# A change to a kernel

A Trainium2 kernel in Tile. Each change is traced through the code before it is run; then its result is given, and at the end why.

## The inputs

From the reference program:

~~~python
D_MODEL = 1024
BATCH = 1
SEQ = 512
DEPTH = 2
N_META = 16
MIX_WIDTH = D_MODEL
FOX_WIDTH = MIX_WIDTH // 2
RET_WIDTH = MIX_WIDTH - FOX_WIDTH
FOX_HEAD_DIM = 64
FOX_HEADS = FOX_WIDTH // FOX_HEAD_DIM
RET_HEADS = 4
RET_HEAD_DIM = RET_WIDTH // RET_HEADS
D_FF = -(-8 * D_MODEL // (3 * 256)) * 256
BLOCK_Q = 128
RET_CHUNK = 128
ROPE_BASE = 10000.0
EPS = 1e-6
FGATE_BIAS_MEAN = 3.0
RET_LOG_GAMMA = tuple(math.log(1.0 - 2.0 ** (-5 - h)) for h in range(RET_HEADS))
IN_SIZES = (FOX_WIDTH, FOX_WIDTH, FOX_WIDTH, FOX_HEADS, RET_WIDTH, RET_WIDTH, RET_WIDTH, RET_WIDTH)
IN_COLS = sum(IN_SIZES)
SPLIT_POINTS = tuple(int(v) for v in np.cumsum(IN_SIZES)[:-1])
kernel_name = "hymba_fox_retnet_hybrid"
_drawn_inputs = setup_inputs
def setup_inputs(seed: int = 0) -> dict:
    key = jax.random.key(seed)
    ks = jax.random.split(key, 12)
    f32 = jnp.float32
    x = jax.random.normal(ks[0], (BATCH, SEQ, D_MODEL), f32)
    meta_tokens = jax.random.normal(ks[1], (N_META, D_MODEL), f32)
    attn_norm = 1.0 + 0.02 * jax.random.normal(ks[2], (DEPTH, D_MODEL), f32)
    w_in = jax.random.normal(ks[3], (DEPTH, D_MODEL, IN_COLS), f32) * D_MODEL ** -0.5
    b_fgate = FGATE_BIAS_MEAN + 0.5 * jax.random.normal(ks[4], (DEPTH, FOX_HEADS), f32)
    ret_gn = 1.0 + 0.02 * jax.random.normal(ks[5], (DEPTH, RET_WIDTH), f32)
    w_out = jax.random.normal(ks[6], (DEPTH, MIX_WIDTH, D_MODEL), f32) * MIX_WIDTH ** -0.5
    ffn_norm = 1.0 + 0.02 * jax.random.normal(ks[7], (DEPTH, D_MODEL), f32)
    w_gate = jax.random.normal(ks[8], (DEPTH, D_MODEL, D_FF), f32) * D_MODEL ** -0.5
    w_up = jax.random.normal(ks[9], (DEPTH, D_MODEL, D_FF), f32) * D_MODEL ** -0.5
    w_down = jax.random.normal(ks[10], (DEPTH, D_FF, D_MODEL), f32) * D_FF ** -0.5
    final_norm = 1.0 + 0.02 * jax.random.normal(ks[11], (D_MODEL,), f32)
    return {"x": x, "meta_tokens": meta_tokens, "attn_norm": attn_norm, "w_in": w_in,
            "b_fgate": b_fgate, "ret_gn": ret_gn, "w_out": w_out, "ffn_norm": ffn_norm,
            "w_gate": w_gate, "w_up": w_up, "w_down": w_down, "final_norm": final_norm}
def setup_inputs(seed=0):
    import zlib
    import numpy as np
    out = dict(_drawn_inputs(seed))
    spreads = {}
    factors = {'ret_gn': 4.224, 'ffn_norm': 2.727, 'final_norm': 2.824}
    for name, (base, spread) in spreads.items():
        noise = np.random.default_rng([zlib.crc32(name.encode()), seed]).standard_normal(out[name].shape)
        drawn = base * np.exp(spread * noise) if base else spread * noise
        out[name] = __import__('jax').numpy.asarray(drawn.astype(out[name].dtype))
    for name, factor in factors.items():
        out[name] = (out[name] * factor).astype(out[name].dtype)
    return out
~~~

## The kernel

This version passes the check below. Parts that the changes do not touch are left out, as marked.

~~~python
import math
from contextlib import ExitStack
import numpy as np
import concourse.bass as bass
import concourse.tile as tile
from concourse import mybir
from concourse._compat import with_exitstack
F32 = mybir.dt.float32
F32R = mybir.dt.float32r
AF = mybir.ActivationFunctionType
ALU = mybir.AluOpType
D = 1024
NK = D // 128
SEQ = 512
META = 16
T = SEQ + META
DEPTH = 2
FH = 8
FP = FH // 2
RH = 4
DFF = 2816
NF = DFF // 128
ROUNDS = ((0, 3), (3, 7), (7, 11), (11, 15), (15, 19), (19, 22))
PLAIN = 2
HB = NK // 2
EPS = 1e-6
NBLK = SEQ // 128
TP = 128 * (NBLK + 1)
GAMMA = tuple(1.0 - 2.0 ** (-5 - h) for h in range(RH))
NEG = -1.0e30
HALF = T // 2
PSTEP = 416
@with_exitstack
def hybrid_kernel(ctx, tc, x_t, w_in, w_fl, w_out, w_gate, w_up, w_down, vecs, b_fg, rope, decay, mask, ident, out_t):
    nc = tc.nc
    const = ctx.enter_context(tc.tile_pool(name="const", bufs=1))
    state = ctx.enter_context(tc.tile_pool(name="state", bufs=1))
    wp = ctx.enter_context(tc.tile_pool(name="wp", bufs=2))
    tmp = ctx.enter_context(tc.tile_pool(name="tmp", bufs=2))
    psd = ctx.enter_context(tc.tile_pool(name="psd", bufs=2, space=bass.MemoryType.PSUM))
    psa = ctx.enter_context(tc.tile_pool(name="psa", bufs=4, space=bass.MemoryType.PSUM))
    h = [state.tile([128, T], F32, name=f"h{k}") for k in range(NK)]
    idt = const.tile([128, 128], F32, name="idt")
    msk = const.tile([128, T], F32, name="msk")
    pick = const.tile([32 + FH, FH], F32, name="pick")
    vec = const.tile([128, vecs.shape[1]], F32, name="vec")
    nc.scalar.dma_start(vec, vecs)
    bfg = const.tile([FH, DEPTH], F32, name="bfg")
    ones = const.tile([128, 128], F32R, name="ones")
    nc.vector.memset(ones.bitcast(F32), 1.0)
    wide = tmp.tile([128, T], F32R, name="wide", tag="sg", bufs=1)[:, 0:512]
    nc.vector.memset(wide.bitcast(F32), 1.0)
    epsc = const.tile([128, 1], F32, name="epsc")
    nc.vector.memset(epsc, EPS)
    onec = const.tile([128, 1], F32, name="onec")
    nc.vector.memset(onec, 1.0)
    nc.gpsimd.memset(msk[:, 0:T - 128], 0.0)
    p_tiles, t_tiles, pm_tiles, v_tiles, end_tiles, q_tiles, k_tiles, f_tiles = [], [], [], [], [], [], [], []
    rot = {"pm": 0}
    phase = {}
    def enter(name):
        if phase:
            phase["cm"].__exit__(None, None, None)
            phase.clear()
        if name:
            phase["cm"] = tc.tile_pool(name=name, bufs=1, reuse_waits="tile")
            phase[name] = phase["cm"].__enter__()
    def enter_att(l):
        enter("att")
        q_tiles[:] = [phase["att"].tile([128, T], F32R, name=f"qo{s}") for s in range(2)]
        k_tiles[:] = [phase["att"].tile([128, T], F32R, name=f"kc{s}") for s in range(2)]
        f_tiles[:] = [phase["att"].tile([32 + FH, T], F32R, name="fs")]
# ... lines 73 to 77 left out
        p_tiles[:] = [phase["att"].tile([128, PSTEP * NBLK + 128], F32, name="pr")]
        zero(l, ends(p_tiles[0])[96:128, :, META:2 * META])
        v_tiles[:] = [phase["att"].tile([128, TP], F32, name=f"pd{i}") for i in range(2)]
        for t in v_tiles:
            zero(l, t[:, T:TP])
        t_tiles[:] = [phase["att"].tile([128, NBLK + 1, T], F32R, name=f"pt{i}") for i in "hl"]
# ... lines 84 to 87 left out
        pm_tiles[:] = [phase["att"].tile([32, 32], F32, name=f"pm{i}") for i in range(2)] if l == 0 else []
        for t in pm_tiles:
            zero(l, t)
        end_tiles[:] = [phase["att"].tile([128, META], F32R, name=f"re{i}") for i in range(2)]
        for t in end_tiles:
            zero(l, t.bitcast(F32))
    def ends(t):
        return t.rearrange("p (n c) -> p n c", c=2 * META)[:, 4::(PSTEP + 128) // (2 * META)]
    def corners(t):
        return t.rearrange("p j c -> p (j c)").rearrange("p (n c) -> p n c", c=META)[:, ::(T + 128) // META]
    def repeat(vt, c0, n, at):
        nc.scalar.copy(vt[:, at:at + 32 * n].rearrange("p (n c) -> p n c", c=32)[:, :, 0:META],
                       vt[:, c0:c0 + META].unsqueeze(1).broadcast_to([128, n, META]))
    def zero(l, t):
        nc.gpsimd.memset(t, 0.0)
    def take(lst, key):
        t = lst[rot[key] % len(lst)]
        rot[key] += 1
        return t
    def sv(t, real, p0=0, p1=128):
        if real:
            return t[p0:p1, META:T]
        return t[p0:p1, 0:T].rearrange("p (a b) -> p a b", a=2)
    def pv(ps, real, p0=0, p1=128):
        if real:
            return ps[p0:p1, 0, 0:SEQ]
        return ps[p0:p1, :, 0:HALF]
    def pieces(real):
        if real:
            return [(META, T)]
        return [(0, HALF), (HALF, T)]
    def vcol(c):
        return vec[:, c:c + 1]
    def split(hi, lo, src, pinned=False):
        pin(nc.scalar.copy(hi, src), pinned)
        pin(nc.vector.tensor_sub(lo, src, hi.bitcast(F32)), pinned)
    jobs = []
    later = set()
    def fetch(j):
        job = jobs[j]
        if "load" in job:
            job["load"]()
        elif "raw" not in job:
            n = job["src"].shape[1]
            job["raw"] = wp.tile([128, NK, 128], F32, name="raw", tag="raw", bufs=3)
            if j > 1:
                nc.sync.dma_start(job["raw"], job["src"]) if n == NK else \
                    nc.sync.dma_start(job["raw"][:, 0:n], job["src"])
    def wring(tag):
        pool = phase["ffn"] if tag[0] == "f" else wp
        return pool.tile([128, NK, 128], F32R, name=tag, tag=tag, bufs=2 if tag[0] == "f" else 3)
    def convert(j, upto=NK, pinned=False):
        if j >= len(jobs):
            return
        job = jobs[j]
        fetch(j)
        if "make" in job:
            if "w" not in job:
                n = job["n"]
                hi, lo = (wring(job["ring"] + p) for p in ("whi", "wlo"))
# ... lines 148 to 150 left out
        n = job["src"].shape[1]
        if "w" not in job:
            job["w"] = job["own"]() if job["own"] else \
                [(NK, *[wring(i) for i in ("whi", "wlo")])]
            job["split"] = 0
        sub = nc.gpsimd.tensor_sub if job["pool"] else nc.vector.tensor_sub
        while job["split"] < min(n, upto):
            c0 = job["split"]
            c1 = min(n, c0 + (2 if j < 2 and c0 < 4 else 4))
            size, hi, lo = job["w"][c0 // job["w"][0][0]]
            o = c0 % size
# ... lines 162 to 167 left out
            job["split"] = c1
    def dense_steps(src, parts, pool=False, banks=False, ahead=(1, 4), own=None, wait=None, far=False):
        j = len(jobs)
        jobs.append({"src": src, "pool": pool, "own": own})
        def chunk(k0, k, n, xs, cols, ps, done):
            def go():
                convert(j)
                if k == 0:
                    t = [psum_a() for _ in cols] if banks else psum()
                    ps.append(t)
                    ps.append(t if banks else [t[:, b] for b in range(2)])
                size = jobs[j]["w"][0][0]
                _, hi, lo = jobs[j]["w"][(k0 + k) // size]
                wk = (k0 + k) % size
                xh, xl = xs(k)
                for i, (w, x) in enumerate(((hi, xh), (hi, xl), (lo, xh))):
                    for b, (c0, c1) in enumerate(cols):
                        nc.tensor.matmul(ps[1][b][:, 0:c1 - c0], w[:, wk, :], x[:, c0:c1],
                                         start=(k == 0 and i == 0), stop=(k == n - 1 and i == 2))
                if k == n - 1:
                    done(ps[0]) if wait is None else wait.append((ps[0], done))
                for half, at_step in enumerate(ahead):
                    if k0 + k == at_step:
                        convert(j + 1, 4 * half + 4)
                        if far:
                            convert(j + 2, 4 * half + 4)
            return go
        steps = []
        for k0, xs, n, cols, done in parts:
            ps = []
            steps += [chunk(k0, k, n, xs, cols, ps, done) for k in range(n)]
        return steps
    def run(steps):
        for f in steps:
            f()
    def late(f):
        later.add(f)
        return f
    def spread(steps, a, b):
        d = (b - a) / max(len(steps) - 1, 1)
        return [(a + (i + (0.8 if f in later else 0)) * d, f) for i, f in enumerate(steps)]
    def merge(base, *placed):
        todo = sorted((p for group in placed for p in group), key=lambda p: p[0])
        out = []
        for i, f in enumerate(base):
            while todo and todo[0][0] <= i:
                out.append(todo.pop(0)[1])
            out.append(f)
        return out + [f for _, f in todo]
    def psum():
        return psd.tile([128, 2, 512], F32, name="psd", tag="psd")
    def psum_a():
        return psa.tile([128, 512], F32, name="psa", tag="psa")
# ... lines 221 to 223 left out
    def tt(name, dt=F32):
        tag, bufs = tags[name]
        return tmp.tile([128, T], dt, name=name, tag=tag, bufs=bufs)
    def at(tag, dt=F32R, shape=(128, T), bufs=None):
        return phase["att"].tile(list(shape), dt, name=tag, tag=tag, bufs=bufs)
    def fft(tag, dt=F32R, shape=(128, T), bufs=None):
        return phase["ffn"].tile(list(shape), dt, name=tag, tag=tag, bufs=bufs)
    def col_parts(src, cols, pinned=False):
        c_all = slice(cols[0][0], cols[-1][1])
        sh = tt("sqh", F32R)
        sl = tt("sql", F32R)
        split(sh[:, c_all], sl[:, c_all], src[:, c_all], pinned)
        return sh, sl
    def first_rounding(st):
        c = slice(0, T)
        sh, sl = st["parts"] = tt("sqh", F32R), tt("sql", F32R)
        st["rounding"] = pin(nc.scalar.copy(sh[:, c], st["acc"][:, c])).ins
        pin(nc.vector.tensor_sub(sl[:, c], st["acc"][:, c], sh[:, c].bitcast(F32)))
    def col_rstd(parts, n, cols, rname, pinned=False, aside=False):
        c_all = slice(cols[0][0], cols[-1][1])
        views = [psum_a()[:, 0:c1 - c0] for c0, c1 in cols]
# ... lines 245 to 263 left out
    RSC = -1.0 / (2.0 * D)
    FULL = ((0, HALF), (HALF, T))
    REAL = ((META, T),)
    def pin(f, pinned=True):
        if pinned:
            tc.keep_in_program_order(f)
        return f
    def scale_split(st, gcol, cols, then=None):
        c = slice(cols[0][0], cols[-1][1])
        st["x"] = []
        for k in range(NK):
            xh = state.tile([128, T], F32R, name=f"xh{k}", tag=f"xh{k}")
            xl = state.tile([128, T], F32R, name=f"xl{k}", tag=f"xl{k}")
# ... lines 277 to 282 left out
            if then and k in then:
                then[k]()
    def squares(st, cols, pinned=False, att=True):
        c = slice(cols[0][0], cols[-1][1])
        acc = tt("ss")
# ... lines 288 to 302 left out
        with ExitStack() if att else tc.high_priority():
            st["parts"] = col_parts(acc, cols)
    def rstd(st, cols, rname="R", pinned=False):
        st["R"] = col_rstd(st["parts"], D, cols, rname, pinned)
    def mix_tile(i):
        return at(f"mxh{i}"), at(f"mxl{i}")
    V_ATTN, V_FFN, V_FIN, V_GN = 0, 2 * NK, 4 * NK, 5 * NK
    ROWS = ((0, 64), (64, 128))
    def load_gates(l, st):
        st["wfr"] = wp.tile([128, NK, FH], F32, name="wfr", tag="wfr", bufs=1)
        nc.sync.dma_start(st["wfr"], w_fl[l])
    def gate_weights(l, st, pinned=False):
        st["wf"] = [at(f"mx{p}2", shape=(128, HB, 128)) for p in "hl"]
        for i, wf in enumerate(st["wf"]):
            nc.gpsimd.memset(wf.bitcast(F32), 0.0)
            split(wf[:, :, 0:FH], wf[:, :, 32:32 + FH], st["wfr"][:, HB * i:HB * i + HB], pinned)
# ... lines 319 to 341 left out
    def forget_sums(l, st):
        z = st["z"]
        z2 = tt("z2")[0:FH]
        with ExitStack() if l else tc.high_priority():
            nc.vector.scalar_tensor_tensor(z, z, RSC, st["R"][0:FH, :], ALU.mult, ALU.mult)
            nc.scalar.activation(z2, z, AF.Abs, bias=bfg[:, l:l + 1])
            nc.scalar.activation(z2, z2, AF.Exp, scale=-1.0)
            nc.scalar.activation(z2, z2, AF.Ln, bias=onec[0:FH])
            nc.vector.tensor_scalar(z, z, bfg[:, l:l + 1], 0.0, ALU.add, ALU.min)
            nc.vector.tensor_tensor_scan(z2, z2, z, 0.0, ALU.add, ALU.subtract)
            nc.scalar.copy(f_tiles[0][0:FH], z2)
            nc.vector.tensor_sub(f_tiles[0][32:32 + FH], z2, f_tiles[0][0:FH].bitcast(F32))
    LOGS = "natural_log_exp_and_others"
    ROOTS = "abs_reciprocal_sqrt_and_small"
    def silu(t, then=None):
        nc.scalar.activation(t, t, AF.Silu)
        if then:
            tc.keep_in_program_order(nc.scalar.preload_act_table_set(then))
    def transpose_into(src, offs):
        out = []
        for j0 in range(0, len(offs), 4):
            grp = offs[j0:j0 + 4]
            ps = psum_a()
            for j, o in enumerate(grp):
                nc.tensor.transpose(ps[:, 128 * j:128 * j + 128], src[:, o:o + 128], idt)
            out.append((j0, len(grp), ps[:, 0:128 * len(grp)].rearrange("p (j q) -> p j q", j=len(grp))))
        return out
    def fox_dense(l, g, ly, real, st):
        QC = REAL if real else FULL
# ... lines 371 to 406 left out
        def v_done(ps):
            vt = v_tiles[0]
            for t, (c0, c1) in zip(ps, FULL):
                nc.vector.scalar_tensor_tensor(vt[:, c0:c1], t[:, 0:c1 - c0], RSC, ly["R"][:, c0:c1],
                                               ALU.mult, ALU.mult)
            repeat(vt, SEQ, 1, SEQ + 32)
            if not real:
                repeat(vt, 0, 2, SEQ + 64)
            st["vt"] = vt
        def own():
            return [(HB, *[at(f"mx{p}{i}", shape=(128, HB, 128)) for p in "hl"]) for i in range(2)]
        return [dense_steps(w_in[l, 3 * g + i], [(0, lambda k: ly["x"][k], NK, c, f)], g > 0 or (i == 2 and not first), i == 2,
                            ((), (6, 6))[i] if first and i < 2 else (1, 4), own if first and i == 2 else None, ly["wait"] if first and i < 2 else None)
                for i, (c, f) in enumerate(((QC, q_done), (FULL, k_done), (FULL, v_done)))]
    def fox_steps(g, st, ly, real):
# ... lines 422 to 424 left out
        def values():
            st["v"] = [at(f"vv{s}", shape=(128, 5, 128)) for s in range(2)]
            for j0, n, p3 in transpose_into(st["vt"], KOFF):
                for s in range(2):
                    v = st["v"][s][:, j0:j0 + n]
                    a0, a1 = ROWS[s]
                    b0, b1 = ROWS[1 - s]
                    nc.scalar.copy(v[:, :, a0:a1], p3[:, :, a0:a1])
                    nc.vector.tensor_sub(v[:, :, b0:b1], p3[:, :, a0:a1], v[:, :, a0:a1].bitcast(F32))
            st["mt"] = at("mixt", F32)
        def span(b):
            nq = META if b < 0 else 128
            nk = META if b < 0 else META + 128 * (b + 1)
            return nq, nk, (0 if b < 0 else META + 128 * b)
        def scores(s, b):
# ... lines 440 to 445 left out
            for c0, c1 in segs:
# ... lines 447 to 450 left out
                nm = tmp.tile([128, 1], F32, name="nmax", tag="nmax", bufs=6)
# ... lines 452 to 458 left out
            if b < 0:
                rsum = tmp.tile([META, 1], F32, name="rsum", tag="rsum", bufs=4)
            else:
                if (s, b) == (0, 0):
                    st["sums"] = tmp.tile([128, NBLK, 2], F32, name="sums", tag="sums")
# ... lines 464 to 477 left out
        def normalise():
            if "open" in info:
                pr, rs = info.pop("open")
                nc.vector.reciprocal(rs, rs)
                nc.vector.tensor_scalar_mul(pr, pr, rs)
# ... lines 483 to 528 left out
        steps = []
        n = len(todo)
        lag = 3
        for i in range(n + lag):
# ... lines 533 to 536 left out
            if i >= lag:
# ... lines 538 to 540 left out
                steps.append(lambda a=(s, b): turn(*a))
        steps.append(lambda: product(1))
        cut = len(steps) - lag - 1
        return steps[:cut], steps[cut:]
    KOFF = (0, 128, 256, 384, SEQ)
    KLEN = (128, 128, 128, 128, META)
    def ret_dense(l, hd, ly, real, st, which, other):
        QC = REAL if real else FULL
        def rope_done(nm, rl):
            def go(ps):
                xsw = tt("xsw")
                nc.scalar.copy(sv(xsw, rl, 0, 64), pv(ps, rl, 64, 128))
                nc.scalar.copy(sv(xsw, rl, 64, 128), pv(ps, rl, 0, 64))
                nc.vector.tensor_mul(sv(xsw, rl), sv(xsw, rl), sv(ly["sr"], rl))
                t1 = tt("tq")
                nc.vector.tensor_mul(sv(t1, rl), pv(ps, rl), sv(ly["cr"], rl))
                nc.vector.tensor_add(sv(t1, rl), sv(t1, rl), sv(xsw, rl))
                th = at(nm + "h")
                tl = at(nm + "l")
                split(sv(th, rl), sv(tl, rl), sv(t1, rl))
                st[nm] = (th, tl)
            return go
        def v_done(ps):
            vr = v_tiles[1]
            nc.vector.scalar_tensor_tensor(sv(vr, False), pv(ps, False), RSC, sv(ly["R"], False), ALU.mult, ALU.mult)
            repeat(vr, SEQ, 2, SEQ + 32)
            st["vr"] = vr
        def g_done(ps):
            sg = tt("sg")
            nc.vector.scalar_tensor_tensor(sv(sg, real), pv(ps, real), RSC, sv(ly["R"], real), ALU.mult, ALU.mult)
            st["sg"] = sg
            if hd > 1:
                with tc.issue_after(other["rounded"]) if hd == 2 else ExitStack():
                    silu(sv(sg, real), LOGS)
                return
            u, v = sv(tt("ge"), real), sv(at("gr", F32), real)
            x = sv(sg, real)
            nc.vector.tensor_scalar_max(u, x, -80.0)
            nc.scalar.activation(u, u, AF.Exp, scale=-1.0)
            nc.scalar.activation(v, u, AF.Ln, bias=onec)
            nc.scalar.activation(v, v, AF.Exp, scale=-1.0)
            st["open"] = u, v, x
        base = 3 * FP + 4 * hd
        job = {"q": (0, QC, rope_done("rq", real)), "k": (1, FULL, rope_done("rk", False)),
               "v": (2, FULL, v_done), "g": (3, QC, g_done)}
        return sum([dense_steps(w_in[l, base + job[c][0]], [(0, lambda k: ly["x"][k], NK, job[c][1], job[c][2])], True)
                    for c in which], [])
    def ret_steps(l, hd, st, real):
        QC = REAL if real else FULL
        qlo = META if real else 0
        kept = {}
        def values():
            vh = at("rvh", shape=(128, 5, 128))
            vl = at("rvl", shape=(128, 5, 128))
            mean = tmp.tile([128, 5, 1], F32, name="mean", tag="mean")
# ... lines 596 to 608 left out
        def q_start(j):
            return max(qlo, KOFF[j] if j < 4 else SEQ)
        def scores(grp):
# ... lines 612 to 621 left out
            for j in grp:
# ... lines 623 to 626 left out
                for c0, c1 in (((0, HALF), (HALF, n)) if n > 512 else ((0, n),)):
                    if ps is None or n > 512:
                        ps = psum_a()
                    off = used if len(grp) > 1 else 0
                    sc = ps[0:kn, off:off + c1 - c0]
                    ko = KOFF[j]
                    for i, (a, b) in enumerate(((kh, qh), (kh, ql), (kl, qh))):
                        nc.tensor.matmul(sc, a[:, ko:ko + kn], b[:, q0 + c0:q0 + c1], start=(i == 0), stop=(i == 2))
                    reads.append((kn, slice(used + c0, used + c1), sc, slice(d0 + c0, d0 + c1)))
                kept[j] = (used, grp[0])
                used += n
# ... lines 638 to 641 left out
            full = used if kn == 128 else used - n
            with tc.high_priority() if hd == RH - 1 and grp[0] == 2 else ExitStack():
                st["rounded"] = nc.scalar.copy(sh[:, 0:full], sd[:, 0:full]).ins
                nc.vector.tensor_sub(sl[:, 0:full], sd[:, 0:full], sh[:, 0:full].bitcast(F32))
# ... lines 646 to 653 left out
        def product(grp):
# ... lines 655 to 659 left out
            for j in grp:
                used, g0 = kept[j]
                q0 = q_start(j)
                qa = max(q0, META)
                sh, sl = kept["t", g0]
                if j == 4:
                    nc.tensor.matmul(po[:, SEQ - META:SEQ], vh[:, 4, :], kept["e"], start=False, stop=True)
                else:
                    for i, (a, b) in enumerate(((vh, sh), (vh, sl), (vl, sh))):
                        nc.tensor.matmul(po[:, qa - META:SEQ], a[:, j, :], b[:, used + qa - q0:used + T - q0],
                                         start=(j == 0 and i == 0), stop=False)
                if j == 0 and not real:
                    pm = psum_a()
                    for i, (a, b) in enumerate(((vh, sh), (vh, sl), (vl, sh))):
                        nc.tensor.matmul(pm[:, 0:META], a[:, 0, :], b[:, 0:META], start=(i == 0), stop=(i == 2))
                    nc.scalar.copy(d[:, 0:META], pm[:, 0:META])
                if j == 4:
# ... lines 677 to 687 left out
                    with tc.high_priority():
                        st["parts"] = col_parts(sq, QC)
        def weigh():
            if "open" in st:
                u, v, x = st.pop("open")
                tc.keep_in_program_order(nc.vector.scalar_tensor_tensor(u, u, 1.0, v, ALU.add, ALU.mult))
                nc.vector.scalar_tensor_tensor(v, u, 2.0, v, ALU.subtract, ALU.mult)
                nc.vector.tensor_mul(x, x, v)
            d, sg = st["d"], st["sg"]
            nc.vector.tensor_mul(sv(d, real), sv(d, real), sv(sg, real))
        def head_norm():
            d = st["d"]
            r = col_rstd(st["parts"], 128, QC, "r", aside=hd == 2 and not real)
            gn = tmp.tile([128, 1], F32, name="gn", tag="gn")
            nc.vector.tensor_scalar_mul(gn, vcol(V_GN + l * RH + hd), (1.0 if hd < 2 else -1.0) / 256.0)
            nc.vector.scalar_tensor_tensor(sv(d, real), sv(d, real), gn, sv(r, real), ALU.mult, ALU.mult)
        def gate():
            d = st["d"]
            mh, ml = mix_tile(2 * (hd % 2) + 1)
            split(sv(mh, real), sv(ml, real), sv(d, real))
            st["mix"] = (mh, ml)
        G = ((0,), (1,), (2, 3, 4))
        return [values] + [lambda g=g: scores(g) for g in G] + [lambda g=g: product(g) for g in G] + [weigh, head_norm, gate]
    def add_h(m, real):
        def go(ps):
            if isinstance(ps, list):
                for t, (c0, c1) in zip(ps, REAL if real else FULL):
                    nc.vector.tensor_add(h[m][:, c0:c1], t[:, 0:c1 - c0], h[m][:, c0:c1])
            else:
                with tc.high_priority():
                    nc.vector.tensor_add(sv(h[m], real), pv(ps, real), sv(h[m], real))
        return go
    def out_proj(l, rnd, mix, real):
        cols = REAL if real else FULL
        xs = lambda k: mix[k]["mix"]
        return sum([dense_steps(w_out[l, rnd, m2], [(4 * s, xs, 4, cols, add_h(2 * m2 + s, real)) for s in range(2)],
                                rnd == 0 or m2 < 2, rnd == 1 and m2 == 1, far=rnd == 1 and m2 == 3) for m2 in range(NK // 2)], [])
    def ffn(l, st, real, last):
        QC = REAL if real else FULL
        t0 = META if real else 0
        w = (T - t0) // 2
        HC = ((t0, t0 + w), (t0 + w, T))
        xs = lambda k: st["x"][k]
        sgs, acts = {}, {}
        held = []
        def two(t):
            return t[:, t0:T].rearrange("p (a b) -> p a b", a=2)
        def act_tile(f):
            return fft(f"ah{f % 8}"), fft(f"al{f % 8}")
        def g_done(f):
            def go(ps):
                sg = tt("sg")
                if isinstance(ps, list):
                    for v, (c0, c1) in zip(ps, QC):
                        nc.vector.scalar_tensor_tensor(sg[:, c0:c1], v[:, 0:c1 - c0], RSC, st["R"][:, c0:c1],
                                                       ALU.mult, ALU.mult)
                else:
                    nc.vector.scalar_tensor_tensor(sv(sg, real), pv(ps, real), RSC, sv(st["R"], real), ALU.mult, ALU.mult)
                silu(sv(sg, real))
                sgs[f] = sg
            return go
        def u_done(f):
            def go(ps):
                u = tt("tq")
                nc.vector.scalar_tensor_tensor(sv(u, real), pv(ps, real), RSC, sv(st["R"], real), ALU.mult, ALU.mult)
                nc.vector.tensor_mul(sv(u, real), sv(u, real), sv(sgs[f], real))
                fh, fl = act_tile(f)
                split(sv(fh, real), sv(fl, real), sv(u, real))
                acts[f] = (fh, fl)
            return go
        def x_forms(k):
            def go():
                if k == 0:
                    st["t"] = [[fft(f"t{p}{i}", shape=(128, 2, 4, w)) for p in "hl"] for i in range(2)]
                s = fft("S", F32, (128, 6, w), 2)
                a, b = ((h[k][:, c0:c1], h[HB + k][:, c0:c1]) for c0, c1 in HC)
                g0, g1 = vcol(V_FFN + l * NK + k), vcol(V_FFN + l * NK + HB + k)
                with tc.issue_after(st["scaled"].ins) if real else ExitStack():
                    nc.scalar.activation(s[:, 0:2], two(h[k]), AF.Copy, scale=g0)
                nc.vector.tensor_sub(s[:, 2], s[:, 1], s[:, 0])
                for i in range(2):
                    nc.vector.scalar_tensor_tensor(s[:, 3 + i], b[1], g1, s[:, 1 + i], ALU.mult, ALU.subtract)
                nc.vector.scalar_tensor_tensor(s[:, 5], a[1], g1, s[:, 4], ALU.mult, ALU.subtract)
                th, tl = (t[:, k % 2] for t in st["t"][k // 2])
                split(th, tl, s[:, 2:6])
            return go
        def t_form(i):
            return lambda k: [t[:, k % 2, i] for t in st["t"][k // 2]]
        def x_block(row, col):
            c0, c1 = HC[col]
            return lambda k: [t[:, c0:c1] for t in st["x"][HB * row + k]]
        def add_job(**job):
            job["ring"] = "f" if len(jobs) % 2 else ""
            jobs.append(job)
            return len(jobs) - 1
        def need(j):
            for i in range(j, min(j + 3, len(jobs))):
                if i <= j or "make" in jobs[i]:
                    convert(i)
        def splits(hi, lo, src):
            nc.scalar.copy(hi, src)
            nc.vector.tensor_sub(lo, src, hi.bitcast(F32))
        def product(j, o, x, bank, fresh, final, n=HB, done=None):
            def chunk(k):
                def go():
                    if k == 0:
                        need(j)
                    _, hi, lo = jobs[j]["w"][0]
                    xh, xl = x(k)
                    for i, (a, b) in enumerate(((hi, xh), (hi, xl), (lo, xh))):
                        nc.tensor.matmul(bank()[:, 0:b.shape[-1]], a[:, o + k, :], b, start=(fresh and k == 0 and i == 0),
                                         stop=(k == n - 1 and i == 2), skip_group_check=not (fresh and final))
                    if k == n - 1 and done:
                        done()
                return go
            return [chunk(k) for k in range(n)]
        class Unit:
            def __init__(self, f):
                self.f = f
                self.t = {}
                self.w1 = add_job(load=self.load, make=self.make1, n=NK)
            def rest(self):
                self.w2 = add_job(load=self.load, make=self.make2, n=NK)
                self.w3 = add_job(load=self.load, make=self.make3, n=NK)
            def last(self):
                self.w4 = add_job(load=self.load, make=self.make4, n=HB)
            def load(self):
                if "a" not in self.t:
                    for n, src, pool, tag, bufs in (("a", w_gate, wp, "raw", 3), ("b", w_up, phase["ffn"], "fraw", 2)):
                        self.t[n] = pool.tile([128, NK, 128], F32, name=tag, tag=tag, bufs=bufs)
                        nc.sync.dma_start(self.t[n], src[l, self.f])
            def make1(self, hi, lo):
                splits(hi, lo, self.t["a"])
            def make2(self, hi, lo):
                a, b = self.t["a"], self.t["b"]
                s = self.t["s"] = fft("S", F32, (128, NK, 128), 2)
                nc.vector.tensor_add(s[:, HB:NK], b[:, 0:HB], b[:, HB:NK])
                nc.vector.tensor_sub(s[:, 0:HB], s[:, HB:NK], a[:, 0:HB])
                splits(hi, lo, s)
            def make3(self, hi, lo):
                a, b = self.t["a"], self.t["b"]
                nc.vector.tensor_sub(b[:, 0:HB], a[:, 0:HB], b[:, 0:HB])
                splits(hi, lo, b)
            def make4(self, hi, lo):
                a, s = self.t["a"], self.t["s"]
                nc.vector.tensor_sub(a[:, HB:NK], a[:, HB:NK], s[:, 0:HB])
                splits(hi, lo, a[:, HB:NK])
            def bank(self, n):
                def go():
                    if n not in self.t:
                        if n == "x":
                            self.t["x"] = psum_a()
                        else:
                            ps = self.t["zy"] = psum()
                            self.t["z"], self.t["y"] = ps[:, 0], ps[:, 1]
                    return self.t[n]
                return go
            def keep(self, i):
                def go():
                    if i == 0:
                        self.t["e"] = fft("e", F32, (128, 3, w), 2)
                    with tc.high_priority():
                        nc.scalar.copy(self.t["e"][:, i], self.t["x"][:, 0:w])
                        if i == 2:
                            e3 = self.t["e"][:, 2]
                            nc.vector.tensor_add(e3, self.t["y"][:, 0:w], e3)
                return go
            def done(self):
# ... lines 856 to 860 left out
                nc.vector.scalar_tensor_tensor(sg[:, c], sg[:, c], RSC, st["R"][:, c], ALU.mult, ALU.mult)
                silu(sg[:, c], None if self.f < NF - 1 else ROOTS if last else LOGS)
                u = tt("tq")
                nc.vector.scalar_tensor_tensor(u[:, c], sg[:, c], RSC, st["R"][:, c], ALU.mult, ALU.mult)
# ... lines 865 to 869 left out
                acts[self.f] = (fh, fl)
            def head(self):
                x, y, z = (self.bank(n) for n in "xyz")
                return (product(self.w1, 0, x_block(0, 0), x, True, False, done=self.keep(0))
                        + product(self.w1, HB, x_block(1, 0), z, True, True))
            def middle(self):
                x, y = (self.bank(n) for n in "xy")
                return (product(self.w2, 0, t_form(2), x, False, False, done=self.keep(1))
                        + product(self.w2, HB, t_form(0), y, True, False)
                        + product(self.w3, 0, t_form(1), x, False, False, done=self.keep(2)))
            def tail(self):
                x, y = (self.bank(n) for n in "xy")
                return (product(self.w3, HB, t_form(3), x, False, True)
                        + product(self.w4, 0, x_block(1, 1), y, False, True, done=self.done))
        def down_job(p, f0, f1):
            n = f1 - f0
            t = {}
            def load():
                if t:
                    return
                t["r"] = wp.tile([128, NK, 128], F32, name="raw", tag="raw", bufs=3)
                for s in range(2):
                    nc.sync.dma_start(t["r"][:, s * n:s * n + n], w_down[l, 2 * p + s, :, f0:f1])
            return add_job(load=load, make=lambda hi, lo: splits(hi, lo, t["r"][:, 0:2 * n]), n=2 * n)
        def down(j, s, m, f0, f1, banks):
            n = f1 - f0
            ps = []
            def chunk(k):
                def go():
                    if k == 0:
                        need(j)
                        ps.append([psum_a() for _ in HC] if banks else psum())
                    t = ps[0] if banks else [ps[0][:, b] for b in range(2)]
                    cols = QC if real and not banks else HC
                    _, hi, lo = jobs[j]["w"][0]
                    fh, fl = acts[f0 + k]
                    for i, (a, b) in enumerate(((hi, fh), (hi, fl), (lo, fh))):
                        for v, (c0, c1) in zip(t, cols):
                            nc.tensor.matmul(v[:, 0:c1 - c0], a[:, s * n + k, :], b[:, c0:c1],
                                             start=(k == 0 and i == 0), stop=(k == n - 1 and i == 2))
                    if k == n - 1:
                        if banks:
                            for v, (c0, c1) in zip(t, HC):
                                nc.vector.tensor_add(h[m][:, c0:c1], v[:, 0:c1 - c0], h[m][:, c0:c1])
                        else:
                            nc.vector.tensor_add(sv(h[m], real), pv(ps[0], real), sv(h[m], real))
                return go
            return [chunk(k) for k in range(n)]
        steps = []
        tails = []
        fills = []
        for r, (f0, f1) in enumerate(ROUNDS):
            for f in range(f0, f1):
                if f < PLAIN:
                    steps += dense_steps(w_gate[l, f], [(0, xs, NK, QC, g_done(f) if f else held.append)], banks=f == 1, far=f == 0)
                    steps += dense_steps(w_up[l, f], [(0, xs, NK, QC, u_done(f))])
                    continue
                u = Unit(f)
                steps += u.head()
                for v in tails:
                    v.last()
                    steps += v.tail()
                tails = []
                u.rest()
                steps += u.middle()
                if fills:
                    p, g0, g1 = fills.pop(0)
                    j = down_job(p, g0, g1)
                    steps += down(j, 0, 2 * p, g0, g1, not real)
                    u.last()
                    steps += u.tail()
                    steps += down(j, 1, 2 * p + 1, g0, g1, False)
                else:
                    tails = [u]
            for p, g0, g1 in fills:
                j = down_job(p, g0, g1)
                for s in range(2):
                    steps += down(j, s, 2 * p + s, g0, g1, False)
            fills = [(p, f0, f1) for p in range(NK // 2)]
        n = f1 - f0
        js = [down_job(p, f0, f1) for p, _, _ in fills]
        if not last:
            for p in range(NK // 2):
                for s in range(2):
                    steps += down(js[p], s, 2 * p + s, f0, f1, False)
        else:
            PA, PB = (t0, t0 + 272), (t0 + 272, T)
            ca, cb = slice(*PA), slice(*PB)
            na, nb = PA[1] - PA[0], PB[1] - PB[0]
            fin = {}
            def add_part(m, c0, c1, bank):
                def go():
                    f = nc.vector.tensor_add(h[m][:, c0:c1], bank()[:, 0:c1 - c0], h[m][:, c0:c1])
                    if c0 > t0:
                        pin(f)
                return go
            rnd = []
            for c0, c1 in (PA, PB):
                for m in range(NK):
                    ps = []
                    def bank(ps=ps):
                        if not ps:
                            ps.append(psum_a())
                        return ps[0]
                    rnd += product(js[m // 2], m % 2 * n, lambda k, c0=c0, c1=c1: [t[:, c0:c1] for t in acts[f0 + k]],
                                   bank, True, True, n, add_part(m, c0, c1, bank))
            def scale_a(m):
                nc.scalar.activation(fin["ya"][m // HB][:, m % HB], h[m][:, ca], AF.Copy, scale=gf[:, m:m + 1])
            def scale_b(*ms):
                for m in ms:
                    pin(nc.scalar.activation(fin["yb"][:, m], h[m][:, cb], AF.Copy, scale=gf[:, m:m + 1]))
            def square_b(m):
                if m == 0:
                    t = fft("S", F32, (128, 6, w), 2)
                    fin["one"] = [t[:, i, 0:nb] for i in range(3)]
                    fin["acc"], fin["rb"], fin["tb"] = (t[:, i, 0:nb] for i in range(3, 6))
                    d = fin["acc"]
                elif m < NK - 3:
                    fin["sq", m] = d = tt("sq")[:, 0:nb]
                else:
                    d = fin["one"][m - NK + 3]
                pin(nc.scalar.activation(d, h[m][:, cb], AF.Square))
            def sum_b(m):
                pin(nc.vector.tensor_add(fin["acc"], fin["acc"], fin["sq", m]))
            def out(y, r, k, c0, c1):
                pair = r.unsqueeze(1).broadcast_to([128, 2, c1 - c0])
                pin(nc.vector.tensor_mul(y, y, pair))
                nc.sync.dma_start(out_t[k:k + 2, :, c0 - META:c1 - META].rearrange("k p c -> p k c"), y)
            def out_a(k):
                out(fin["ya"][k // HB][:, k % HB:k % HB + 2], fin["ra"], k, *PA)
            def out_b(k):
                out(fin["yb"][:, k:k + 2], fin["rb"], k, *PB)
            def root(r, v):
                pin(nc.scalar.activation(r, v, AF.Abs_reciprocal_sqrt, bias=epsc, scale=1.0 / D))
            def newton(i, r, v, a):
                if i == 0:
                    pin(nc.vector.tensor_mul(a, r, r))
                elif i == 1:
                    pin(nc.vector.scalar_tensor_tensor(a, v, D * EPS, a, ALU.add, ALU.mult))
                else:
                    pin(nc.vector.scalar_tensor_tensor(r, a, 3.0 * D, r, ALU.subtract, ALU.mult))
            def sums(v, parts):
                for i, t in enumerate(parts):
                    nc.tensor.matmul(v, ones if t.dtype == F32R else ones.bitcast(F32), t, start=(i == 0), stop=(i == len(parts) - 1))
# ... lines 1014 to 1026 left out
            def after_0():
                hi, lo, acc = fin["a"]
                pin(nc.vector.tensor_sub(lo, acc, hi.bitcast(F32)))
                square_b(0)
            def after_1():
                square_b(1)
            def after_2():
                fin["va"] = psum_a()[:, 0:na]
                sums(fin["va"], fin["a"][0:2])
                fin["ra"], fin["ta"] = (fft("e", F32, (128, T), 2)[:, 0:na] for _ in range(2))
                root(fin["ra"], fin["va"])
                sum_b(1)
                square_b(2)
            def after_3():
                for i in range(3):
                    newton(i, fin["ra"], fin["va"], fin["ta"])
                sum_b(2)
                square_b(3)
                out_a(0)
                scale_b(0)
            def after_4():
                sum_b(3)
                square_b(4)
                scale_b(1)
            def after_5():
                square_b(5)
                scale_b(2)
            def after_6():
                sum_b(4)
                square_b(6)
# ... lines 1057 to 1071 left out
            places = [(end, after_a)] + [(end + n * (i + 1), f) for i, f in enumerate(
                (after_0, after_1, after_2, after_3, after_4, after_5, after_6, after_7))]
            steps += merge(rnd, places)
        for i in range(HB):
            steps.insert(NK + 4 + 7 * i, x_forms(i))
        steps.insert(NK + 4, lambda: g_done(0)(held[0]))
        steps.insert(NK + 4, lambda: rstd(st, QC))
        steps.insert(4, lambda: squares(st, QC, False, False))
        return steps
    gf = const.tile([128, NK], F32, name="gf")
    nc.vector.tensor_scalar_mul(gf, vec[:, V_FIN:V_FIN + NK], RSC)
    def layer(l):
        real = l == DEPTH - 1
        QC = REAL if real else FULL
# ... lines 1086 to 1088 left out
        def ropes():
            for i, n in enumerate(("cr", "sr")):
                t = at(n, F32)
                nc.sync.dma_start(t, rope[i])
                nc.vector.scalar_tensor_tensor(t, t, RSC, ly["R"], ALU.mult, ALU.mult)
                ly[n] = t
        def fd(g):
            return fox_dense(l, g, ly, real, fox[g])
        def rd(hd, which):
            return ret_dense(l, hd, ly, real, ret[hd], which, ret[RH - 1])
# ... lines 1099 to 1102 left out
        def start():
            if l == 0:
                idle = psum_a()
                for _ in range(9):
                    nc.tensor.matmul(idle, ones, wide, start=True, stop=True)
                def piece(queue, c0, c1):
                    for j in range(2):
                        fetch(j)
                        queue.dma_start(jobs[j]["raw"][:, c0:c1], jobs[j]["src"][:, c0:c1])
# ... lines 1112 to 1119 left out
                def parts(k):
                    for j in range(2):
                        convert(j, upto[k], True)
                scale_split(ly, V_ATTN, FULL, {k: lambda k=k: parts(k) for k in upto})
                gate_weights(0, ly, True)
            else:
                scale_split(ly, V_ATTN + l * NK, FULL)
        def start_ffn():
            scale_split(ff, V_FFN + l * NK, QC)
        q, k, v = fd(0)
        qk = [f for pair in zip(q, k) for f in pair]
        stats = [lambda: rstd(ly, FULL, pinned=l == 0)]
        gates = [lambda: forget_gates(l, ly)]
        def first_parts():
            first_rounding(ly)
            convert(3, NK, True)
        def aside():
            for i, (ps, done) in enumerate(ly["wait"]):
                t = tt("tq")
                pin(nc.scalar.copy(sv(t, False), pv(ps, False)))
                ly["wait"][i] = t, done
            convert(4, NK, True)
        def scaled():
            t, done = ly["wait"].pop(0)
            done(t)
        sums = [lambda: forget_sums(l, ly)]
# ... lines 1146 to 1151 left out
        def ret_places(hd, *places):
            f = rs[hd]
            return list(zip(places, (f[0], f[1], f[2], f[4], f[3], f[5], f[6], f[7], f[8], f[9])))
# ... lines 1155 to 1192 left out
def kernel(x, meta_tokens, attn_norm, w_in, b_fgate, ret_gn, w_out, ffn_norm, w_gate, w_up, w_down, final_norm):
# ... lines 1194 to 1208 left out
    def tiles(w):
        n = w.shape[2] // 128
        return w.reshape(DEPTH, w.shape[1] // 128, 128, n, 128).transpose(0, 3, 2, 1, 4)
    def col(v):
        return v.reshape(-1, 128).T
# ... lines 1214 to 1221 left out
        "w_gate": tiles(a["w_gate"]),
        "w_up": tiles(a["w_up"]),
# ... lines 1224 to 1233 left out
    for n, v in ins.items():
        v = np.ascontiguousarray(v)
        arrays[n] = v
        args.append(nc.dram_tensor(n, v.shape, mybir.dt.from_np(v.dtype), kind="ExternalInput").ap())
    args.append(nc.dram_tensor("out_t", (NK, 128, SEQ), F32, kind="ExternalOutput").ap())
# ... lines 1239 to 1244 left out
~~~

## The check

Each version is built for the chip and then run in the instruction-level simulator with its race detector on. The run must end, and the outputs must be finite and agree with the reference within bounds. A version can fail by a data race, a semaphore race, a deadlock, NaN or inf, wrong values, a read of memory that it has not written, or a refusal by the build. The simulator fills memory that was never written with NaN and refuses most reads of bytes that still belong to an earlier tile. Tile gives a tile its slot at its first write; tiles of one tag take their slots in the order in which the code first writes them, while other ready work may be reordered; a deadlock over slots is found when the kernel is built.

## Change 1, to the kernel above

~~~diff
--- before.py
+++ after.py
@@ -20,7 +20,7 @@
 RH = 4
 DFF = 2816
 NF = DFF // 128
-ROUNDS = ((0, 3), (3, 7), (7, 11), (11, 15), (15, 19), (19, 22))
+ROUNDS = ((0, 2), (2, 6), (6, 10), (10, 14), (14, 18), (18, 22))
 PLAIN = 2
 HB = NK // 2
 EPS = 1e-6
@@ -721,7 +721,7 @@
         cols = REAL if real else FULL
         xs = lambda k: mix[k]["mix"]
         return sum([dense_steps(w_out[l, rnd, m2], [(4 * s, xs, 4, cols, add_h(2 * m2 + s, real)) for s in range(2)],
-                                rnd == 0 or m2 < 2, rnd == 1 and m2 == 1, far=rnd == 1 and m2 == 3) for m2 in range(NK // 2)], [])
+                                rnd == 0 or m2 < 3, rnd == 1 and m2 == 1, far=rnd == 1 and m2 > 1) for m2 in range(NK // 2)], [])
     def ffn(l, st, real, last):
         QC = REAL if real else FULL
         t0 = META if real else 0
@@ -916,35 +916,27 @@
                 return go
             return [chunk(k) for k in range(n)]
         steps = []
-        tails = []
         fills = []
+        units = {}
         for r, (f0, f1) in enumerate(ROUNDS):
             for f in range(f0, f1):
                 if f < PLAIN:
-                    steps += dense_steps(w_gate[l, f], [(0, xs, NK, QC, g_done(f) if f else held.append)], banks=f == 1, far=f == 0)
-                    steps += dense_steps(w_up[l, f], [(0, xs, NK, QC, u_done(f))])
+                    steps += dense_steps(w_gate[l, f], [(0, xs, NK, QC, g_done(f) if f else held.append)], banks=f == 1, far=True)
+                    steps += dense_steps(w_up[l, f], [(0, xs, NK, QC, u_done(f))], far=f == 0)
                     continue
-                u = Unit(f)
-                steps += u.head()
-                for v in tails:
-                    v.last()
-                    steps += v.tail()
-                tails = []
+                for i in (f, f + 1) if f == PLAIN else (f,):
+                    if i not in units:
+                        units[i] = Unit(i)
+                        steps += units[i].head()
+                u = units[f]
                 u.rest()
                 steps += u.middle()
-                if fills:
-                    p, g0, g1 = fills.pop(0)
-                    j = down_job(p, g0, g1)
-                    steps += down(j, 0, 2 * p, g0, g1, not real)
-                    u.last()
-                    steps += u.tail()
-                    steps += down(j, 1, 2 * p + 1, g0, g1, False)
-                else:
-                    tails = [u]
-            for p, g0, g1 in fills:
+                p, g0, g1 = fills.pop(0)
                 j = down_job(p, g0, g1)
-                for s in range(2):
-                    steps += down(j, s, 2 * p + s, g0, g1, False)
+                steps += down(j, 0, 2 * p, g0, g1, not real)
+                u.last()
+                steps += u.tail()
+                steps += down(j, 1, 2 * p + 1, g0, g1, False)
             fills = [(p, f0, f1) for p in range(NK // 2)]
         n = f1 - f0
         js = [down_job(p, f0, f1) for p, _, _ in fills]
~~~

### Trace

1. The hunks, in order.
 - `ROUNDS` becomes `((0, 2), (2, 6), ..., (18, 22))`. It touches `acts`, slices of `w_down`, the job sizes `2 * n`, and the final `n`.
 - `out_proj`: third argument `m2 < 3` (one more job's subtraction goes to `nc.gpsimd`) and `far` for `m2 > 1` in round 1. It touches tags `raw`, `whi`, `wlo`.
 - `ffn`, plain part: `far=True` on both gate jobs, `far=f == 0` on the up job. Same tags, plus `fraw` through `Unit.load`.
 - `ffn`, unit part: units 2 and 3 both run `head()` before `middle()` of unit 2. Every unit then takes one fill; the `tails` list and the leftover-fill loop are gone. It touches psd, psa, `e`, `S`, the weight rings and `ah`/`al`.

2. Do the fills balance? Round 0 has f = 0, 1, both of which `continue`, so `fills` starts empty and ends as four entries (p, 0, 2). Round 1 has f = 2..5: four pops. Each later round also has four units and four pops, and the last sets four entries (p, 18, 22). `fills.pop(0)` never meets an empty list. Every f range is applied for p = 0..3 and s = 0, 1, so no product is lost.

3. Does `acts` survive until its readers? Slots go by `f % 8`. Round 1 reads 0, 1 and writes 2..5. Round 2 reads 2..5 and writes 6, 7, 8, 9 in slots 6, 7, 0, 1, whose readers ended in round 1. Round 5 reads 14..17 (slots 6, 7, 0, 1) and writes 18..21 (slots 2..5). Nothing overlaps.

4. Shapes of the down jobs. For round 0, n = 2, so raw columns are 0:4. For the rest n = 4, `t["r"][:, s * n:s * n + n]` ends at 8 = NK, and `a[:, s * n + k, :]` reaches 7. In the last part, `m % 2 * n + k` reaches 4 + 3 = 7. In bounds, and each index is written by `splits(hi, lo, t["r"][:, 0:2 * n])`.

5. Are the end-of-kernel places still right with n = 4? Each m takes n chunks, and `end + n * (i + 1)` uses the same n, so `after_i` still follows chunk i of the second half, provided `end` (left out) is stated in n as well. `after_1` runs `square_b(1)` after `add_part(1, ...)`. Nothing printed holds a literal 3 for n there.

6. Job numbers. With 12 fox, 16 retention and 8 output jobs, a layer's FFN would start at relative 36 (the calls in `layer` are left out). Then g0 = 36, u0 = 37, g1 = 38, u1 = 39, w1(2) = 40, w1(3) = 41, w2(2) = 42, w3(2) = 43, down = 44, w4(2) = 45, w2(3) = 46, w3(3) = 47, down = 48, w4(3) = 49, w1(4) = 50. Even ones take ring `whi` (3 slots), odd units and downs `fwhi` (2). The FFN total is 4 + 80 + 24 = 108 as before.

7. The far conversions: can four weight tiles be needed in three slots? Job 34 (m2 = 2) prepares 35 and 36; job 35 prepares 36 and 37; 36 prepares 37, 38; 37 prepares 38, 39; 38 prepares 39, 40; 39 prepares 40. Except at 39, it reaches the current job plus two, and the tile displaced belongs to the job before, whose matmuls are already written. Job 40 is a `make` job called early through `convert`: it runs during g1, where `x_forms(0)` at step 12 has already used `phase["ffn"]`, so the pool is open. Part of that branch of `convert` is left out, but the guard `if "w" not in job` is printed.

8. `nc.gpsimd.tensor_sub` for m2 = 2: raw and weight tiles are SBUF, and the Trainium skill's ban concerns PSUM operands on GpSimd. No PSUM operand appears.

9. Rings in the new order. Ring f: 41, 43, 45, 47, 49. Tile 45 takes 41's slot, free after `head()` of unit 3. Tile 47 takes 43's, and it is converted by `need(45)`, after the second half of w3(2) has been written. Tile 49 takes 45's, converted by `need(47)` in unit 3's middle, after unit 2's tail. Ring wp: 40, 42, 44, 46, 48, 50. Tile 46 takes 40's, 48 takes 42's, 50 takes 44's, and `need(48)` follows the second half of down 44. No holder waits on its successor. For a later unit with odd base b, f holds b, b+2, b+4: w4 takes w1's slot after the head, and the next f job takes w3's after the second half of w3.

10. Source tiles. Raw: a2, a3, r44, r48, a4. r48 can take a2's slot after `make4` of unit 2 (converted by `need(43)`); a4 takes a3's after `make4` of unit 3 (`need(47)`). `fraw` has two slots: b2 and b3; b4 comes after `make3(2)`. `S` has two: unit 2 and unit 3, then unit 4 after `make4(2)`. `e` has two: units 2 and 3, and unit 4's head follows unit 3's tail. `make4` reads `self.t["s"]`, set by `make2` in the earlier job. All written first.

11. psa, layer 0. At `down(j, 0, ..., not real)` with `banks` true: x2, x3 and two down tiles make exactly four. gate 1's two banks were released by `g_done`. d1 has x3 plus two. It fits.

12. psd, layer 1, is the tight place. `real` makes `banks` False, so the first down half takes `psum()` while `zy` of unit 2 and `zy` of unit 3 fill both slots (`bufs=2`). Unit 2's `zy` is released only after `done`, which is reached through `tail()`, written later. Does this deadlock? The previous order held only one `zy` at that point, so no old fact settles it. The waits: the down half's first matmul waits for a psd slot. Unit 2's tail needs x2 and y2 (held already), w3 = 43, w4 = 45, and t and x blocks. Job 45 was converted by `need(43)` in the middle, before the down half; its slot, `S` and `a` do not depend on the down half. `done` writes `sg` and `tq` in its printed lines; lines 856 to 860 and 865 to 869 are left out. None of the printed lines reads what the down half writes (`h[0]`).

13. Thus the data dependences run tail(2) → done → release → down half, with no data edge back. Only written order puts the down half first, and the tail asks for no new psd tile, so the in-order rule within a tag does not bind it. Ready tail matmuls may be scheduled ahead. Afterwards the second half takes the first half's slot once `tensor_add` has read it, with `zy` of unit 3 in the other. For f = 3, the down half again has the slot that is not `zy3`. The cost is time, not a cycle.

14. Accumulation bits. By the Trainium skill's PSUM page, a first matmul clears a whole bank for its quadrants. Two open units use separate banks: z and y are different halves of one psd tile, and each x is its own psa tile. No clear hits an open group when heads 2 and 3 are adjacent.

15. Weighing: arithmetic, indices, rings and psa all close. The riskiest access is the first down half's psd tile in layer 1, behind two open `zy` tiles. It closes because w4(2) is converted by `need(43)` and `tail()` writes only tiles already held. Remaining doubt lies in the scheduler's reordering there, which would show as a deadlock at build. The forecast is a pass.

Verdict before the run: it passes the check (chance of passing: 77 in 100).

### Result

The version deadlocked.

~~~text
DeadlockException: Deadlock detected!
Tile fwhi_12117 (needed by I-12120, InstTensorCopy from kernel.py::788) is waiting for a slot of tag 'fwhi' (without tag= or offset=, a tile's tag is its name) of pool 'ffn' (bufs=2); all of that tag's slots are held by fwhi_12006, fwhi_12071.
Tile psd_12097 (needed by I-12098, InstMatmult from kernel.py::908) is waiting for a slot of tag 'psd' (without tag= or offset=, a tile's tag is its name) of pool 'psd' (bufs=2); all of that tag's slots are held by psd_11993, psd_12026.
Tile fraw_12358 (needed by I-12359, InstDMACopy from kernel.py::818) is waiting for a slot of tag 'fraw' (without tag= or offset=, a tile's tag is its name) of pool 'ffn' (bufs=2); all of that tag's slots are held by fraw_11965, fraw_12207.
Tile whi_12209 (needed by I-12211, InstTensorCopy from kernel.py::788) is waiting for a slot of tag 'whi' (without tag= or offset=, a tile's tag is its name) of pool 'wp' (bufs=3); all of that tag's slots are held by whi_12042, whi_12090, whi_12157.
Tile raw_12356 (needed by I-12357, InstDMACopy from kernel.py::818) is waiting for a slot of tag 'raw' (without tag= or offset=, a tile's tag is its name) of pool 'wp' (bufs=3); all of that tag's slots are held by raw_11963, raw_12205, raw_12305.
If the tiles on a line above must be live at the same time, raise bufs= for their tag or give some of them another tag.
  line 1231, in kernel: with tile.TileContext(nc) as tc:
~~~

## Trying a fix

In layer 1, psd_12097 is the first down half's tile. Its slots are held by psd_11993 and psd_12026, the `zy` pairs of units 2 and 3, both opened by the early `head()`. Unit 2's pair is freed only by `done`, reached in `tail()`, written later. fwhi_12117, w3 of unit 3, waits for fwhi_12006 (w3 of unit 2) and fwhi_12071 (w4 of unit 2), whose last readers are in that tail: so its matmuls did not pass the blocked half, as steps 12 and 13 supposed. The whi, raw and fraw lines follow. The setting line is the `for i in (f, f + 1)` loop. A repair can supply that one half PSUM outside psd. Psa has room, and layer 0 takes this route; later units hold one `zy` there.

~~~diff
--- before.py
+++ after.py
@@ -934,5 +934,5 @@
                 p, g0, g1 = fills.pop(0)
                 j = down_job(p, g0, g1)
-                steps += down(j, 0, 2 * p, g0, g1, not real)
+                steps += down(j, 0, 2 * p, g0, g1, not real or f == PLAIN)
                 u.last()
                 steps += u.tail()
~~~

With `banks` true for unit 2's fill, the half takes two psa tiles beside x2 and x3: exactly four, as in layer 0. The psd tag then holds only the two `zy` pairs until `done`. `HC` splits the columns from META to T into two runs of 256, all written in `acts`, and the add uses the same runs. The risk is a hidden fault in the last part, where n is now 4 and `end` is left out. A pass is likely. Chance of passing: 86 in 100.

The patched version passed the check.

The run confirms that moving this one half to psa lets the build finish and the values agree; the patched version was not run on a chip. It cures the fault. It gives up the single wide piece of that half in layer 1: two psa banks and two runs of 256 columns replace it. Writing `u.tail()` before that half would be another place to mend; that order was not run. The order the scheduler took was inferred from the message, not printed.

## Why change 1 failed

The rule that decides the case is that a tile gets its slot at its first write, that a tag of `bufs=2` holds two live tiles, and that inside `tc.manual_schedule(engines={mybir.EngineType.PE})`, in which this kernel runs its plan, PE issues its matmuls in written order, so a blocked one holds up those written after it. Other ready work may be reordered, but here the plan runs under `tc.manual_schedule(engines={mybir.EngineType.PE})`, so the matmuls which free a slot cannot be scheduled ahead of a blocked one written before them. The kernel before the change ran `v.tail()` for unit 2 before any `down`, so no half met two open `zy` tiles.

On a chip. The build stops while the instructions are being ordered, so no program exists and nothing reaches a chip.

The trace in hindsight. Step 12 found the place: `zy` of units 2 and 3 "fill both slots" while the half takes `psum()`. Step 13 went wrong with "Ready tail matmuls may be scheduled ahead": the plan runs under `tc.manual_schedule` on PE, which keeps the matmuls in written order. Counting live psd tiles in written order would have given three for two slots. Step 15 named the right risk and closed it on the same supposition.

Step 10 also erred in one place: a4 does not have to take a3's slot. By a count of ids, the message shows both held at once, because r44 gives its slot back as soon as job 44 is split. This does not touch the fault. The job counts of steps 6 and 9 fit the message's ids.

To carry over. When a change opens a second unit before the first is closed and PE is under `tc.manual_schedule`, count the live tiles of each tag against its `bufs` in written order, and here for each layer's `banks` value; the scheduler cannot hoist the releasing matmuls past a blocked one.
